# A change to a kernel

A Trainium2 kernel in raw Bass. Each change is traced through the code before it is run; then its result is given, and at the end why.

## The inputs

From the reference program:

~~~python
D_MODEL = 1024
BATCH = 1
SEQ = 256
DEPTH = 2
D_FF = 2816
GDN_HEADS = 8
GDN_DK = 128
GDN_DV = 128
CONV_K = 4
CHUNK = 64
MLA_HEADS = 8
Q_LORA = 384
KV_LORA = 256
QK_NOPE = 128
QK_ROPE = 64
V_HEAD = 128
ROPE_THETA = 10000.0
Q_BLOCK = 128
EPS = 1e-6
N_MOD = 9
GDN_QK = GDN_HEADS * GDN_DK
GDN_V = GDN_HEADS * GDN_DV
GDN_CONV_C = 2 * GDN_QK + GDN_V
MLA_QK = QK_NOPE + QK_ROPE
IN_SIZES = (GDN_CONV_C, GDN_V, GDN_HEADS, GDN_HEADS, Q_LORA, KV_LORA, QK_ROPE, D_MODEL, D_MODEL)
N_IN = GDN_CONV_C + GDN_V + 2 * GDN_HEADS + Q_LORA + KV_LORA + QK_ROPE + 2 * D_MODEL
MEM_LEN = 256
RMS_EPS = 1e-6
NEG_INF = -1e30
FOX_HEAD_DIM = 64
FOX_HEADS = (D_MODEL // 2) // FOX_HEAD_DIM
DIFF_QK_DIM = 64
DIFF_V_DIM = 2 * DIFF_QK_DIM
DIFF_HEADS = (D_MODEL // 2) // DIFF_V_DIM
ATTN_IN_WIDTH = 3 * FOX_HEADS * FOX_HEAD_DIM + FOX_HEADS + DIFF_HEADS * (4 * DIFF_QK_DIM + DIFF_V_DIM)
MLSTM_HEADS = 4
MLSTM_V_DIM = D_MODEL // MLSTM_HEADS
MLSTM_QK_DIM = MLSTM_V_DIM // 2
def setup_inputs(seed=0):
    out = dict(first_inputs(seed))
    for name, value in second_inputs(seed + 1).items():
        if name != "x":
            out[name + "_2"] = value
    return out
def setup_inputs(seed=0):
    import zlib
    import numpy as np
    out = dict(_drawn_inputs(seed))
    spreads = {}
    factors = {'mla_q_lat_gain': 7.07,
     'mla_kv_lat_gain': 3.098,
     'mla_q_norm': 7.186,
     'mla_k_norm': 7.267,
     'mix_norm_2': 4.035,
     'xattn_norm_2': 8.0,
     'mem_norm_2': 8.0,
     'ffn_norm_2': 4.45,
     'diff_lq2_2': 4.779,
     'diff_lk2_2': 8.0,
     'diff_subln_2': 7.915,
     'mlstm_b_i_2': 8.0,
     'mlstm_head_norm_2': 8.0,
     'ffn_conv_b_2': 4.237,
     'final_norm_2': 2.812}
    for name, (base, spread) in spreads.items():
        noise = np.random.default_rng([zlib.crc32(name.encode()), seed]).standard_normal(out[name].shape)
        drawn = base * np.exp(spread * noise) if base else spread * noise
        out[name] = __import__('jax').numpy.asarray(drawn.astype(out[name].dtype))
    for name, factor in factors.items():
        out[name] = (out[name] * factor).astype(out[name].dtype)
    return out
~~~

## The kernel

This version passes the check below. Parts that the changes do not touch are left out, as marked.

~~~python
from contextlib import ExitStack
import math
import numpy as np
import concourse.bass as bass
from concourse import mybir
F32 = mybir.dt.float32
I32 = mybir.dt.int32
ALU = mybir.AluOpType
ACT = mybir.ActivationFunctionType
AXX = mybir.AxisListType.X
P = 128
T = 256
D = 1024
KD = D // P
DEPTH = 2
DFF = 2816
NF = DFF // P
EPS = 1e-6
RING = 7
TPS = 16
NEG = -1e30
GH = 8
MH = 8
FH = 8
# ... lines 25 to 30 stand in the diff
SLABS_2 = 2 * (9 + 4 + 4 + 16 + 33)
SLABS = DEPTH * SLABS_1 + SLABS_2
# ... lines 33 to 40 left out
def columns(table):
    at, out = 0, {}
# ... lines 43 to 45 left out
    return out, at
C1, N1 = columns(_C1)
C2, N2 = columns(_C2)
# ... lines 49 to 55 stand in the diff
        self.before = {n: 0 for n in PER_LAYER}
        self.local = {n: 0 for n in PER_LAYER}
    def enter(self, layer):
# ... lines 59 to 61 left out
        self.layer = layer
# ... lines 63 to 69 left out
        self.layer = None
    def value(self, name, more=0):
        v = self.before[name] + self.local[name] + more
        return v if self.layer is None else self.layer * PER_LAYER[name] + v
    def next(self, name, n=1):
        self.local[name] += n
        return self.value(name)
def build(nc, wstream, xT, memT, pos, par1, par2, pars, const, outT):
    ctx = ExitStack()
    with ctx:
# ... lines 80 to 86 left out
        sq = sb("sq", [P, KD, T])
# ... lines 88 to 92 left out
        mods = sb("mods", [P, 72])
        mulc = sb("mulc", [P, 48])
# ... lines 95 to 100 left out
        small = sb("small", [P, 256])
# ... lines 102 to 105 left out
        psum = ctx.enter_context(nc.psum_tensor("psum", [P, 8, 512], F32))
# ... lines 107 to 109 left out
        ones, ident, upper, rot = K("ones"), K("ident"), K("upper"), K("rot")
        level = [kst[:, CK["levels"][0] + P * s:CK["levels"][0] + P * (s + 1)] for s in range(7)]
        half = [kst[:, CK["half"][0] + P * s:CK["half"][0] + P * (s + 1)] for s in range(2)]
        def C(name, j=0):
            a = C1[name][0] + j
            return p1c[:, a:a + 1]
        def L2(layer, name, j=0):
            a = C2[name][0] + j
            return p2[:, layer, a:a + 1]
        def S(name, j=0):
            a = CS[name][0] + j
            return psm[:, a:a + 1]
        def area(at, *shape):
            n = int(np.prod(shape))
            v = arena[:, at:at + n]
            if len(shape) == 1:
                return v
            names = "abcd"[:len(shape)]
            kw = {m: s for m, s in zip(names, shape)}
            return v.rearrange(f"p ({' '.join(names)}) -> p {' '.join(names)}", **kw)
# ... lines 130 to 132 left out
        qkv = area(0, 24, T)
        zg = area(6144, 8, T)
        gates = area(8192, 16, T)
        lat = area(12288, 6, T)
        ba = area(13824, 2, T)
        TMP = 14336
        MT = area(TMP, 8, P)
# ... lines 140 to 146 stand in the diff
        vn = area(TMP + 8192, 8, P)
        RB = area(TMP + 9216, 4, P)
        ktok = area(TMP + 9728, 4, P)
        SB = area(TMP + 10240, 4, P)
# ... lines 151 to 159 left out
        LB = area(TMP + 6144, 2, 2, 2, T)
# ... lines 161 to 178 left out
        slab_used = sem("slab_used")
        bank_free = sem("bank_free")
        products_for_dve = sem("products_for_dve")
        products_for_act = sem("products_for_act")
        operands_of_dve = sem("operands_of_dve")
        inputs_for_act = sem("inputs_for_act")
        operands_of_act = sem("operands_of_act")
        functions_for_dve = sem("functions_for_dve")
# ... lines 187 to 194 left out
        def col(at, b, n=1):
# ... lines 196 to 230 left out
        def _(sp):
# ... lines 232 to 258 left out
        def _(pe):
            cnt = Count()
            at = [0, 0]
            def slab_wait(i, more=0):
                turn = 16 * (i // RING + 1 + (0 if cnt.layer is not None else at[1]))
                v = turn if cnt.layer is None else cnt.layer * (16 * TURNS_1) + turn
                pe.wait_ge(landed[i % RING], v + more)
            def tile_at(slot, t, n=P):
                return ring[:, slot, t * P:t * P + n]
            def fresh():
                pe.wait_ge(bank_free, cnt.value("bank_free"))
            def linear(nt, kt, rhs, event=None, tps=TPS, burst=False):
                fresh()
                left = nt * kt
                t = 0
                job = 0
                for n in range(nt):
                    if n % 2 == 0:
                        if job >= 3 and not burst:
                            pe.wait_ge(bank_free, cnt.value("bank_free", job - 2))
                        job += 1
                    out = psum[:, (job - 1) % 4, (n % 2) * T:(n % 2 + 1) * T]
                    for k in range(kt):
                        if event and n == 0:
                            pe.wait_ge(sems[event], cnt.next(event))
                        if t == 0:
                            slab_wait(at[0])
                        mm = pe.matmul(out, lhsT=tile_at(at[0] % RING, t), rhs=rhs(k), start=k == 0,
                                       stop=k == kt - 1)
                        t += 1
                        left -= 1
                        if t == tps or left == 0:
                            mm.then_inc(slab_used, 1)
                            at[0] += 1
                            t = 0
                cnt.local["bank_free"] += job
# ... lines 295 to 336 left out
            def tokens_out(nslab, lhs):
                fresh()
                for j in range(nslab):
                    slab_wait(at[0])
                    if j >= 3:
                        pe.wait_ge(bank_free, cnt.value("bank_free", j - 2))
                    for t in range(2):
                        for k in range(KD):
                            mm = pe.matmul(psum[:, j % 4, t * T:(t + 1) * T],
                                           lhsT=lhs(k)[:, t * P:(t + 1) * P],
                                           rhs=ring[:, at[0] % RING, k * T:(k + 1) * T], start=k == 0,
                                           stop=k == KD - 1)
# ... lines 349 to 357 stand in the diff
                for b in range(n512):
                    mm = pe.matmul(psum[:, b], lhsT=ones, rhs=src[:, 2 * b:2 * b + 2].rearrange("p a t -> p (a t)"),
                                   start=True, stop=True)
                mm.then_inc(products_for_act, 1)
            def attention(kind):
                units = heads_plan(kind)
                n = len(units)
                for i in range(n + 2):
# ... lines 366 to 383 left out
                    if 0 <= i - 2 < n:
# ... lines 385 to 395 left out
                        if u["out"]:
                            mm.then_inc(products_for_dve, 1)
                pe.wait_ge(operands_of_dve, cnt.next("operands_of_dve"))
            def rows(src, nh, width):
                for i in range(nh):
                    a = i * width
                    mm = pe.matmul(psum[:, a // 512, a % 512:a % 512 + width],
# ... lines 403 to 412 stand in the diff
                                      ident)
                mm.then_inc(products_for_dve, 1)
                for g in range(2):
                    pe.wait_ge(operands_of_dve, cnt.next("operands_of_dve"))
                    for j in range(4):
                        hh = 4 * g + j
                        mm = pe.matmul(psum[:, j], lhsT=ident[:, hh:hh + 1].broadcast_to((P, P)),
                                       rhs=ba[:, :, :].rearrange("p a t -> p (a t)"), start=True, stop=True)
                    mm.then_inc(products_for_dve, 1)
# ... lines 422 to 449 stand in the diff
                                pe.matmul(psum[:, 2 + u // 4, u % 4 * P:(u % 4 + 1) * P], lhsT=TTI[:, u],
                                          rhs=XB[:, u], start=True, stop=True)
# ... lines 452 to 485 stand in the diff
                norm(3)
                linear(12, 3, lambda k: lat[:, k], event="operands_of_dve", tps=12)
                norm(2)
                linear(8, 2, lambda k: lat[:, 3 + k], event="operands_of_dve", burst=True)
                fresh()
                slab_wait(at[0])
# ... lines 492 to 513 left out
                mm.then_inc(products_for_dve, 1)
# ... lines 515 to 521 stand in the diff
                tokens_out(4, lambda k: memn[:, k])
# ... lines 523 to 528 left out
            pe.wait_ge(bank_free, cnt.next("bank_free", 3))
            with pe.Fori(0, DEPTH) as layer:
# ... lines 531 to 534 left out
                at[0] = 12
# ... lines 536 to 552 stand in the diff
                cnt.leave(("bank_free", "operands_of_dve", "operands_of_act"))
            at[:] = [0, DEPTH * TURNS_1]
            norm(KD)
# ... lines 556 to 561 left out
            rows(fr[:, 0], FH, T).then_inc(products_for_dve, 1)
# ... lines 563 to 565 left out
            pe.wait_ge(operands_of_dve, cnt.next("operands_of_dve"))
# ... lines 567 to 577 stand in the diff
            pe.wait_ge(operands_of_dve, cnt.next("operands_of_dve"))
            for t in range(2):
                pe.transpose(psum[:, 5, t * P:(t + 1) * P], fr[:, 1, t * P:(t + 1) * P], ident)
            rows(fr[:, 0], LH, T).then_inc(products_for_dve, 1)
# ... lines 582 to 584 left out
            for i in range(LH):
                for a in range(2):
                    mm = pe.matmul(psum[:, i // 2, i % 2 * T:(i % 2 + 1) * T], lhsT=ones, rhs=sq[:, 2 * i + a],
                                   start=a == 0, stop=a == 1)
# ... lines 589 to 605 stand in the diff
                act.drain()
                E(std[:], std[:], ACT.Exp, scale=-0.5).then_inc(functions_for_dve, 1)
                if shift is not None:
                    for k in range(kt):
                        act.wait_ge(inputs_for_act, cnt.next("inputs_for_act"))
                        E(dst[:, k], dst[:, k], ACT.Identity, bias=shift(k)).then_inc(operands_of_act, 1)
            def roots(nb, scale, dst, squares=None):
                squares = rs8b if squares is None else squares
# ... lines 614 to 623 left out
            def in_place(dst, func, event="functions_for_dve", scale=1.0, bias=0.0):
                act.wait_ge(inputs_for_act, cnt.next("inputs_for_act"))
                E(dst, dst, func, scale=scale, bias=bias).then_inc(sems[event], 1)
# ... lines 627 to 639 left out
            def attention(kind):
                units = heads_plan(kind)
                n = len(units)
                for i in range(n + 1):
                    if i < n:
                        b = i % 2
                        act.wait_ge(inputs_for_act, cnt.next("inputs_for_act"))
                        for m in range(len(units[i]["maps"])):
                            for t in range(2):
                                src = LB[:, b, m, t]
                                if kind == "mem":
                                    src = psum[:, b * 2, t * T:(t + 1) * T]
# ... lines 652 to 680 left out
            def gelu_gates(layer):
                def one(n, s, i):
                    v = cnt.value("inputs_for_act", s + 1)
                    act.wait_ge(inputs_for_act, v if i is None else i * RING + v)
                    a = C2["cb"][0]
                    bias = p2[:, layer, a + s:a + s + 1] if i is None else p2[:, layer, bass.ds(i * RING + (a + s), 1)]
                    E(gate4[:, 0], gate4[:, 0], ACT.Gelu_apprx_tanh, bias=bias).then_inc(functions_for_dve, 1)
# ... lines 688 to 690 left out
                for s in range(NF // RING * RING, NF):
# ... lines 692 to 698 stand in the diff
                return zero8[:, k:k + 1]
            act.wait_ge(inputs_in, 96)
            act.wait_ge(fills_ready, 1)
            E(cond[:], psm[:, CS["c"][0]:CS["c"][1]], ACT.Silu).then_inc(functions_for_dve, 1)
            act.wait_ge(inputs_for_act, cnt.next("inputs_for_act"))
            E(cosT[:], cosT[:], ACT.Sin)
            E(sinT[:], sinT[:], ACT.Sin).then_inc(functions_for_dve, 1)
            with act.Fori(0, DEPTH) as layer:
                cnt.enter(layer)
                act.wait_ge(inputs_for_act, cnt.next("inputs_for_act"))
                E(C("a_neg"), C("a_neg"), ACT.Exp).then_inc(functions_for_dve, 1)
# ... lines 710 to 721 stand in the diff
                in_place(small[:, NEG_EG:NEG_EG + 16], ACT.Exp)
                for g in range(2):
                    act.wait_ge(inputs_for_act, cnt.next("inputs_for_act"))
                    E(DT, DT, ACT.Exp)
                    E(eg, sq4b[:, :, P:T], ACT.Exp).then_inc(functions_for_dve, 1)
                    for s in range(1, 7):
# ... lines 728 to 733 stand in the diff
                norm(2, None, None)
                cnt.local["slab_used"] += 5
                roots(4, 1.0 / 192, rs8b, sq4b)
# ... lines 737 to 743 stand in the diff
            softplus_tail(fr[:, 0], fr[:, 1])
            attention("fox")
            act.wait_ge(inputs_for_act, cnt.next("inputs_for_act"))
            E(col(LAM, 0, 2), col(LAM, 0, 2), ACT.Exp).then_inc(functions_for_dve, 1)
# ... lines 748 to 765 stand in the diff
            V = nc.vector
            D = dve.drain
            TS, TT, STT = V.tensor_scalar, V.tensor_tensor, V.scalar_tensor_tensor
            at = [0]
# ... lines 770 to 772 left out
            def inverse_root(r=None, m=None, rr=None):
                r = std[:] if r is None else r
                m = ms[:] if m is None else m
                dve.wait_ge(functions_for_dve, cnt.next("functions_for_dve"))
# ... lines 777 to 780 left out
                STT(out=m, in0=m, scalar=-0.5, in1=rr, op0=ALU.mult, op1=ALU.mult)
# ... lines 782 to 790 stand in the diff
                           op1=ALU.mult).then_inc(sems["inputs_for_act" if shifted else "operands_of_dve"], 1)
            def jobs(nt, kt, tps=TPS, per=2):
                for j in range((nt + per - 1) // per):
                    n = min(per, nt - per * j)
                    last = (per * j + n) * kt - 1
                    dve.wait_ge(slab_used, cnt.value("slab_used", last // tps + 1))
                    yield per * j, n, psum[:, j % 4, 0:n * T].rearrange("p (a t) -> p a t", a=n)
                cnt.local["slab_used"] += (nt * kt + tps - 1) // tps
# ... lines 799 to 805 stand in the diff
                        last = TT(x[:, n0:n0 + n], x[:, n0:n0 + n], b, ALU.add)
                    else:
                        for a in range(n):
# ... lines 809 to 814 stand in the diff
                dve.wait_ge(landed[slab % RING], v if i is None else i * 32 + v)
# ... lines 816 to 825 left out
            def swiglu(ada=False):
                step = 2 if ada else 1
                cnt.local["slab_used"] += 0
                def one(s, i):
# ... lines 830 to 838 left out
                    dst = hidden[:, s] if i is None else hidden[:, bass.ds(i * RING + s, 1)].rearrange("p a t -> p (a t)")
# ... lines 840 to 845 left out
                if ada:
                    done = NF // RING * RING
# ... lines 848 to 864 left out
            def conv_taps(dst, src, taps):
                nt = len(taps)
                first = 4 - nt
# ... lines 868 to 882 left out
            def attention(kind, scale):
                units = heads_plan(kind)
                n = len(units)
                def stage(i):
# ... lines 887 to 889 left out
                    for m in range(nm):
                        s = psum[:, b * 2 + m].rearrange("p (a t) -> p a t", a=2)
                        dst = LB[:, b, m]
# ... lines 893 to 968 left out
            def delta_rule():
                U8 = upper.unsqueeze(1).broadcast_to((P, 8, P))
                I8 = ident.unsqueeze(1).broadcast_to((P, 8, P))
                def lev(s):
# ... lines 973 to 981 stand in the diff
                TS(ba[:, 1], ba[:, 1], 0.0, None, ALU.max)
# ... lines 983 to 1003 left out
                for g in range(2):
# ... lines 1005 to 1011 left out
                    last.then_inc(inputs_for_act, 1)
                    dve.wait_ge(functions_for_dve, cnt.next("functions_for_dve"))
                    TT(DT, DT, U8, ALU.mult)
                    TT(qe, qkv[:, 4 * g:4 * g + 4, P:T], eg, ALU.mult)
# ... lines 1016 to 1043 stand in the diff
                    D()
# ... lines 1045 to 1059 stand in the diff
                        bc = BC + 8 + 4 * g + j
# ... lines 1061 to 1072 stand in the diff
                D()
                for k in range(KD):
                    TT(h[:, k], h[:, k], zg[:, k], ALU.mult).then_inc(operands_of_dve, 1)
            def mla():
                norm(lat[:, 0:3], 3, lambda k: C("q_lat_gain", k), lat, shifted=False)
                copy_out(12, 3, lambda a, n: area(a * T, n, T), tps=12)
                norm(lat[:, 3:5], 2, lambda k: C("kv_lat_gain", k), lat[:, 3:5], shifted=False)
                for j in range(4):
                    dve.wait_ge(slab_used, cnt.value("slab_used", 1))
                    V.tensor_copy(kn[:, 2 * j:2 * j + 2], psum[:, j].rearrange("p (a t) -> p a t", a=2)).then_inc(bank_free, 1)
# ... lines 1083 to 1124 left out
                    TT(krs[r, i], kr[r], rs8[r, i], ALU.mult)
# ... lines 1126 to 1132 stand in the diff
                for n0, n, b in jobs(8, KD):
                    V.tensor_copy(xv[:, :, n0 * P:n0 * P + T], b).then_inc(bank_free, 1)
# ... lines 1135 to 1141 stand in the diff
                    V.tensor_copy(cbuf[:, :, 3:3 + T],
                                                  psum[:, s % RING % 4].rearrange("p (a t) -> p a t", a=2)).then_inc(bank_free, 1)
# ... lines 1144 to 1152 left out
                    dst = hidden[:, s] if i is None else hidden[:, bass.ds(i * RING + s, 1)].rearrange("p a t -> p (a t)")
# ... lines 1154 to 1198 left out
            with dve.Fori(0, DEPTH) as layer:
# ... lines 1200 to 1203 left out
                for n in range(12):
                    if n >= 2:
                        dve.wait_ge(slab_used, cnt.value("slab_used", n - 1))
# ... lines 1207 to 1209 left out
                norm(x, KD, lambda k: mulc[:, k:k + 1], h)
# ... lines 1211 to 1217 stand in the diff
                        V.tensor_copy(zg[:, n0 - 24:n0 - 22], b).then_inc(bank_free, 1)
                    else:
                        V.tensor_copy(ba[:, 0], b[:, 0])
                        TS(ba[:, 1], b[:, 1], C("dt"), None, ALU.add).then_inc(bank_free, 1)
                D()
# ... lines 1223 to 1232 stand in the diff
                mla()
                for n0, n, b in jobs(8, KD):
                    v = gates[:, 8 + n0:8 + n0 + n]
                    TT(v, v, b, ALU.mult)
# ... lines 1237 to 1245 stand in the diff
            V.memset(kz, 0.0)
            V.memset(va, 0.0)
            D()
            for n0, n, b in jobs(17, KD):
                if n0 < 8:
                    V.tensor_copy(qa[:, n0:n0 + n], b).then_inc(bank_free, 1)
# ... lines 1252 to 1305 left out
            residual(KD, None)
# ... lines 1307 to 1313 stand in the diff
                    V.tensor_copy(og[:, n0 - 8:n0 - 6], b).then_inc(bank_free, 1)
                else:
                    TS(fr[:, 0], b[:, 0], S("b_i"), None, ALU.add)
                    TS(fr[:, 1], b[:, 1], S("b_f"), None, ALU.add).then_inc(bank_free, 1)
            D()
            D().then_inc(inputs_for_act, 1)
            D().then_inc(inputs_for_act, 1)
# ... lines 1321 to 1338 left out
            TT(sq[:], h[:], h[:], ALU.mult).then_inc(operands_of_dve, 1)
# ... lines 1340 to 1344 left out
                TT(h[:, k], h[:, k], og[:, k], ALU.mult).then_inc(operands_of_dve, 1)
# ... lines 1346 to 1353 stand in the diff
            D().then_inc(result_ready, 1)
# ... lines 1355 to 1361 left out
def slabs_of(*parts, tps=TPS):
    tiles = np.concatenate([p.reshape(-1, P, P) for p in parts])
# ... lines 1364 to 1381 left out
def lay_out(i):
    w = []
    par1, par2 = [], []
    for l in range(DEPTH):
# ... lines 1386 to 1391 left out
        at = np.cumsum([0, 3072, 1024, 8, 8, 384, 256, 64, 1024, 1024])
        qkv, z, b, a, ql, kl, kp, ga, gb = (win[:, at[n]:at[n + 1]] for n in range(9))
# ... lines 1394 to 1414 left out
    for l in range(DEPTH):
        if l == 0:
            win = np.asarray(i["attn_w_in_2"][0])
            at = np.cumsum([0, 512, 512, 512, 8, 512, 512, 512])
# ... lines 1419 to 1422 left out
        else:
            win = np.asarray(i["mlstm_w_in_2"][0])
            at = np.cumsum([0, 1024, 1024, 4, 4, 1024])
# ... lines 1426 to 1487 left out
~~~

## The check

Each version is built for the chip and then run in the instruction-level simulator with its race detector on. The run must end, and the outputs must be finite and agree with the reference within bounds. A version can fail by a data race, a semaphore race, a deadlock, NaN or inf, wrong values, a read of memory that it has not written, or a refusal by the build. The simulator fills memory that was never written with NaN and refuses most reads of bytes that still belong to an earlier tile.

## Change 1, to the kernel above

~~~diff
--- before.py
+++ after.py
@@ -25,6 +25,8 @@
 DH = 4
 LH = 4
 XH = 4
+FILL_NORMS = (32, 24)
+FILL_DECAY, FILL_T, FILL_X = 16, 4, 4
 XSCALE = 1.0 / 16
 LAMBDA_INIT = 0.8 - 0.6 * math.exp(0.0)
 SLABS_1 = 36 + 33 + 17 + 3 + 8 + 4 + 3 + 2 + 4 + 4 + 33
@@ -49,7 +51,7 @@
 CS, NS = columns(_CS)
 CK, NK = columns(_CK)
 PER_LAYER = dict(slab_used=SLABS_1, bank_free=106, products_for_dve=46, products_for_act=30,
-                 operands_of_dve=97, operands_of_act=44, inputs_for_act=52, functions_for_dve=82)
+                 operands_of_dve=107, operands_of_act=52, inputs_for_act=60, functions_for_dve=81)
 class Count:
     def __init__(self):
         self.layer = None
@@ -140,7 +142,7 @@
         TI = area(TMP + 1024, 8, P)
         TTI = area(TMP + 2048, 8, P)
         XB = area(TMP + 3072, 8, P)
-        EB = area(TMP + 4096, 8, P)
+        EBS = [area(TMP + 4096, 8, P), area(TMP + 9216, 8, P)]
         QK = area(TMP + 5120, 8, P)
         DT = area(TMP + 6144, 8, P)
         vtok = area(TMP + 7168, 8, P)
@@ -349,9 +351,12 @@
                     mm.then_inc(slab_used, 1)
                     at[0] += 1
                 cnt.local["bank_free"] += nslab
-            def norm(kt):
-                pe.wait_ge(operands_of_dve, cnt.next("operands_of_dve"))
+            def norm(kt, squared=False):
+                if not squared:
+                    pe.wait_ge(operands_of_dve, cnt.next("operands_of_dve"))
                 for k in range(kt):
+                    if squared and k % 2 == 0:
+                        pe.wait_ge(operands_of_act, cnt.next("operands_of_act"))
                     mm = pe.matmul(psum[:, 7, 0:T], lhsT=ones, rhs=sq[:, k], start=k == 0, stop=k == kt - 1)
                 mm.then_inc(products_for_act, 1)
             def sum_heads(n512, src):
@@ -403,10 +408,31 @@
                                    lhsT=ident[:, i:i + 1].broadcast_to((P, P)), rhs=src, start=True,
                                    stop=True)
                 return mm
+            def filler():
+                total, base, first = 22 * KD, cnt.value("bank_free"), at[0]
+                done = [0]
+                def fill(tiles):
+                    for f in range(done[0], min(done[0] + tiles, total)):
+                        job, n, k = f // TPS, f // KD % 2, f % KD
+                        if f % TPS == 0:
+                            slab_wait(first + job)
+                            if job >= 2:
+                                pe.wait_ge(bank_free, base + (job - 1))
+                        mm = pe.matmul(psum[:, 6 + job % 2, n * T:(n + 1) * T],
+                                       lhsT=tile_at((first + job) % RING, f % TPS), rhs=h[:, k], start=k == 0,
+                                       stop=k == KD - 1)
+                        if f % TPS == TPS - 1:
+                            mm.then_inc(slab_used, 1)
+                    done[0] = min(done[0] + tiles, total)
+                at[0] += 11
+                cnt.local["bank_free"] += 11
+                return fill
             def delta_rule():
-                for _ in range(2):
+                fill = filler()
+                for tiles in FILL_NORMS:
                     pe.wait_ge(operands_of_dve, cnt.next("operands_of_dve"))
                     sum_heads(4, sq)
+                    fill(tiles)
                 pe.wait_ge(operands_of_dve, cnt.next("operands_of_dve"))
                 for a in range(4):
                     mm = pe.transpose(psum[:, 5, a * P:(a + 1) * P], ba[:, a // 2, a % 2 * P:(a % 2 + 1) * P],
@@ -422,28 +448,30 @@
                     for u in range(8):
                         j, c = u // 2, u % 2
                         kk = qkv[:, 8 + 4 * g + j, c * P:(c + 1) * P]
-                        qq = qkv[:, 4 * g + j, c * P:(c + 1) * P]
-                        pe.matmul(psum[:, 4 + u // 4, u % 4 * P:(u % 4 + 1) * P], lhsT=kk, rhs=kk,
-                                  start=True, stop=True)
-                        mm = pe.matmul(psum[:, 6 + u // 4, u % 4 * P:(u % 4 + 1) * P], lhsT=kk, rhs=qq,
+                        mm = pe.matmul(psum[:, 4 + u // 4, u % 4 * P:(u % 4 + 1) * P], lhsT=kk, rhs=kk,
                                        start=True, stop=True)
                     mm.then_inc(products_for_dve, 1)
+                    fill(FILL_DECAY)
                     pe.wait_ge(operands_of_dve, cnt.next("operands_of_dve"))
                     for u in range(8):
+                        pe.transpose(psum[:, u // 4, u % 4 * P:(u % 4 + 1) * P], TTI[:, u], ident)
+                    for u in range(8):
                         j, c = u // 2, u % 2
-                        pe.transpose(psum[:, 6 + u // 4, u % 4 * P:(u % 4 + 1) * P],
-                                     qkv[:, 16 + 4 * g + j, c * P:(c + 1) * P], ident)
-                    for j in range(4):
-                        pe.transpose(psum[:, 5, j * P:(j + 1) * P], qkv[:, 8 + 4 * g + j, 0:P], ident)
-                    for u in range(8):
-                        mm = pe.transpose(psum[:, u // 4, u % 4 * P:(u % 4 + 1) * P], TTI[:, u], ident)
+                        pe.matmul(psum[:, 2 + u // 4, u % 4 * P:(u % 4 + 1) * P],
+                                  lhsT=qkv[:, 8 + 4 * g + j, c * P:(c + 1) * P],
+                                  rhs=qkv[:, 4 * g + j, c * P:(c + 1) * P], start=True, stop=True)
+                        mm = pe.transpose(psum[:, 4 + u // 4, u % 4 * P:(u % 4 + 1) * P],
+                                          qkv[:, 16 + 4 * g + j, c * P:(c + 1) * P], ident)
                     mm.then_inc(products_for_dve, 1)
+                    fill(FILL_T)
                     for s in range(1, 7):
                         pe.wait_ge(operands_of_dve, cnt.next("operands_of_dve"))
                         for u in range(8):
-                            mm = pe.matmul(psum[:, u // 4, u % 4 * P:(u % 4 + 1) * P], lhsT=EB[:, u],
+                            mm = pe.matmul(psum[:, u // 4, u % 4 * P:(u % 4 + 1) * P], lhsT=EBS[s % 2][:, u],
                                            rhs=TI[:, u], start=True, stop=True)
                         mm.then_inc(products_for_act, 1)
+                        fill(FILL_X)
+                        pe.wait_ge(operands_of_dve, cnt.next("operands_of_dve"))
                         pe.wait_ge(operands_of_act, cnt.next("operands_of_act"))
                         for u in range(8):
                             if s < 6:
@@ -452,34 +480,38 @@
                             mm = pe.matmul(psum[:, 4 + u // 4, u % 4 * P:(u % 4 + 1) * P], lhsT=XB[:, u],
                                            rhs=TTI[:, u], start=True, stop=True)
                         mm.then_inc(products_for_dve, 1)
+                        fill(FILL_T)
                     pe.wait_ge(operands_of_dve, cnt.next("operands_of_dve"))
                     for j in range(4):
-                        mm = pe.matmul(psum[:, 0, j * P:(j + 1) * P], lhsT=TTI[:, 2 * j], rhs=RB[:, j],
+                        pe.matmul(psum[:, 0, j * P:(j + 1) * P], lhsT=TTI[:, 2 * j], rhs=RB[:, j],
+                                  start=True, stop=True)
+                    for j in range(4):
+                        mm = pe.transpose(psum[:, 1, j * P:(j + 1) * P], qkv[:, 8 + 4 * g + j, 0:P], ident)
+                    mm.then_inc(products_for_dve, 1)
+                    pe.wait_ge(operands_of_dve, cnt.next("operands_of_dve"))
+                    for j in range(4):
+                        mm = pe.matmul(psum[:, 2, j * P:(j + 1) * P], lhsT=ktok[:, j], rhs=RB[:, j],
                                        start=True, stop=True)
                     mm.then_inc(products_for_dve, 1)
                     pe.wait_ge(operands_of_dve, cnt.next("operands_of_dve"))
                     for j in range(4):
-                        mm = pe.matmul(psum[:, 1, j * P:(j + 1) * P], lhsT=ktok[:, j], rhs=RB[:, j],
-                                       start=True, stop=True)
-                    mm.then_inc(products_for_dve, 1)
-                    pe.wait_ge(operands_of_dve, cnt.next("operands_of_dve"))
-                    for j in range(4):
-                        mm = pe.matmul(psum[:, 2, j * P:(j + 1) * P], lhsT=qkv[:, 8 + 4 * g + j, P:T],
+                        mm = pe.matmul(psum[:, 3, j * P:(j + 1) * P], lhsT=qkv[:, 8 + 4 * g + j, P:T],
                                        rhs=SB[:, j], start=True, stop=True)
                     mm.then_inc(products_for_dve, 1)
                     pe.wait_ge(operands_of_dve, cnt.next("operands_of_dve"))
                     for j in range(4):
-                        mm = pe.matmul(psum[:, 3, j * P:(j + 1) * P], lhsT=TTI[:, 2 * j + 1], rhs=RB[:, j],
+                        mm = pe.matmul(psum[:, 0, j * P:(j + 1) * P], lhsT=TTI[:, 2 * j + 1], rhs=RB[:, j],
                                        start=True, stop=True)
                     mm.then_inc(products_for_dve, 1)
                     pe.wait_ge(operands_of_dve, cnt.next("operands_of_dve"))
                     for u in range(8):
                         j, c = u // 2, u % 2
-                        out = psum[:, 6 + u // 4, u % 4 * P:(u % 4 + 1) * P]
+                        out = psum[:, 4 + u // 4, u % 4 * P:(u % 4 + 1) * P]
                         mm = pe.matmul(out, lhsT=vn[:, u], rhs=QK[:, u], start=True, stop=c == 0)
                         if c == 1:
                             mm = pe.matmul(out, lhsT=SB[:, j], rhs=qe[:, j], start=False, stop=True)
                     mm.then_inc(products_for_dve, 1)
+                fill(22 * KD)
                 pe.wait_ge(operands_of_dve, cnt.next("operands_of_dve"))
                 sum_heads(4, sq)
             def mla():
@@ -515,7 +547,7 @@
                 pe.wait_ge(operands_of_dve, cnt.next("operands_of_dve"))
                 attention("mla")
             def cross(layer):
-                norm(KD)
+                norm(KD, True)
                 linear(8, KD, lambda k: h[:, k], event="operands_of_act")
                 norm(KD)
                 linear(8, KD, lambda k: memn[:, k], event="operands_of_act")
@@ -536,17 +568,15 @@
                 norm(KD)
                 pairs(lambda k: h[:, k], "operands_of_act", ada=True)
                 linear(8, NF, lambda k: hidden[:, k])
-                norm(KD)
+                norm(KD, True)
                 linear(34, KD, lambda k: h[:, k], event="operands_of_act")
-                linear(6, KD, lambda k: h[:, k])
-                linear(16, KD, lambda k: h[:, k])
                 fresh()
                 delta_rule()
                 linear(8, KD, lambda k: h[:, k], event="operands_of_dve")
                 mla()
                 linear(8, KD, lambda k: h[:, k])
                 linear(8, KD, lambda k: gates[:, 8 + k])
-                norm(KD)
+                norm(KD, True)
                 pairs(lambda k: h[:, k], "operands_of_act")
                 linear(8, NF, lambda k: hidden[:, k])
                 assert at[0] == SLABS_1, at[0]
@@ -567,11 +597,11 @@
             sum_heads(2, sq)
             linear(8, KD, lambda k: h[:, k], event="operands_of_dve")
             cross(0)
-            norm(KD)
+            norm(KD, True)
             pairs(lambda k: h[:, k], "operands_of_act")
             pe.wait_ge(operands_of_dve, cnt.next("operands_of_dve"))
             linear(8, NF, lambda k: hidden[:, k])
-            norm(KD)
+            norm(KD, True)
             linear(18, KD, lambda k: h[:, k], event="operands_of_act")
             tokens_out(4, lambda k: h[:, k])
             fresh()
@@ -589,17 +619,21 @@
             mm.then_inc(products_for_act, 1)
             linear(8, KD, lambda k: h[:, k], event="operands_of_dve")
             cross(1)
-            norm(KD)
+            norm(KD, True)
             pairs(lambda k: h[:, k], "operands_of_act")
             pe.wait_ge(operands_of_dve, cnt.next("operands_of_dve"))
             linear(8, NF, lambda k: hidden[:, k])
-            norm(KD)
+            norm(KD, True)
             assert at[0] == SLABS_2, at[0]
         @block.scalar
         def _(act):
             cnt = Count()
             E = nc.scalar.activation
-            def norm(kt, shift, dst):
+            def norm(kt, shift, dst, squared=False):
+                if squared:
+                    for k in range(0, kt, 2):
+                        act.wait_ge(inputs_for_act, cnt.next("inputs_for_act"))
+                        E(sq[:, k:k + 2], x[:, k:k + 2], ACT.Square).then_inc(operands_of_act, 1)
                 act.wait_ge(products_for_act, cnt.next("products_for_act"))
                 E(std[:], psum[:, 7, 0:T], ACT.Ln, bias=epsc[:, 0:1], scale=1.0 / (kt * P))
                 E(ms[:], psum[:, 7, 0:T], ACT.Identity, bias=epsc[:, 0:1], scale=1.0 / (kt * P))
@@ -692,7 +726,7 @@
                     one(s, s, None)
                 cnt.local["inputs_for_act"] += NF
             def cross(layer):
-                norm(KD, zeros, h)
+                norm(KD, zeros, h, True)
                 norm(KD, zeros, memn)
                 attention("mem")
             def zeros(k):
@@ -710,12 +744,11 @@
                 cnt.local["slab_used"] += 12
                 norm(KD, lambda k: mods[:, k:k + 1], h)
                 swiglu_gate(ada=True)
-                norm(KD, lambda k: mods[:, 24 + k:25 + k], h)
+                norm(KD, lambda k: mods[:, 24 + k:25 + k], h, True)
                 conv_silu(12)
                 softplus_tail(ba[:, 1], std[:])
                 in_place(ba[:, 0], ACT.Sigmoid)
                 in_place(zg, ACT.Silu)
-                in_place(gates, ACT.Sigmoid)
                 cnt.local["slab_used"] += 17 + 3 + 8
                 roots(4, 1.0, sq4b)
                 roots(4, 1.0, sq4b)
@@ -728,6 +761,7 @@
                         act.wait_ge(products_for_act, cnt.next("products_for_act"))
                         E(XB.rearrange("p (b a) t -> p b (a t)", a=4), psum[:, 0:2, :], ACT.Identity
                           ).then_inc(operands_of_act, 1)
+                in_place(gates, ACT.Sigmoid)
                 roots(4, 1.0 / P, sq4b)
                 cnt.local["slab_used"] += 4
                 norm(3, None, None)
@@ -737,7 +771,7 @@
                 roots(4, 1.0 / 192, rs8b, sq4b)
                 attention("mla")
                 cnt.local["slab_used"] += 8
-                norm(KD, lambda k: mods[:, 48 + k:49 + k], h)
+                norm(KD, lambda k: mods[:, 48 + k:49 + k], h, True)
                 swiglu_gate()
                 cnt.leave(("slab_used", "products_for_act", "inputs_for_act"))
             norm(KD, zeros, h)
@@ -748,18 +782,18 @@
             attention("diff")
             roots(2, 1.0 / P, sq4b[:, 0:2])
             cross(0)
-            norm(KD, zeros, h)
+            norm(KD, zeros, h, True)
             gelu_gates(0)
-            norm(KD, zeros, h)
+            norm(KD, zeros, h, True)
             conv_silu(4)
             softplus_tail(fr[:, 1], std[:])
             in_place(og, ACT.Sigmoid)
             attention("mlstm")
             roots(2, 1.0 / 256, sq4b[:, 0:2])
             cross(1)
-            norm(KD, zeros, h)
+            norm(KD, zeros, h, True)
             gelu_gates(1)
-            norm(KD, None, None)
+            norm(KD, None, None, True)
         @block.vector
         def _(dve):
             cnt = Count()
@@ -782,9 +816,10 @@
                 D()
                 STT(out=r, in0=m, scalar=1.5, in1=r, op0=ALU.add, op1=ALU.mult)
                 D()
-            def norm(src, kt, gain, dst, shifted=True):
-                D()
-                TT(sq[:, 0:kt], src[:, 0:kt], src[:, 0:kt], ALU.mult).then_inc(operands_of_dve, 1)
+            def norm(src, kt, gain, dst, shifted=True, squared=False):
+                if not squared:
+                    D()
+                    TT(sq[:, 0:kt], src[:, 0:kt], src[:, 0:kt], ALU.mult).then_inc(operands_of_dve, 1)
                 inverse_root()
                 for k in range(kt):
                     STT(out=dst[:, k], in0=src[:, k], scalar=gain(k), in1=std[:], op0=ALU.mult,
@@ -799,7 +834,7 @@
             def copy_out(nt, kt, dst, tps=TPS):
                 for n0, n, b in jobs(nt, kt, tps):
                     V.tensor_copy(dst(n0, n), b).then_inc(bank_free, 1)
-            def residual(nt_kt, gcol):
+            def residual(nt_kt, gcol, squares=True):
                 D()
                 for n0, n, b in jobs(KD, nt_kt):
                     if gcol is None:
@@ -809,6 +844,8 @@
                             last = STT(out=x[:, n0 + a], in0=b[:, a], scalar=mulc[:, gcol + n0 + a:gcol + n0 + a + 1],
                                        in1=x[:, n0 + a], op0=ALU.mult, op1=ALU.add)
                     last.then_inc(bank_free, 1)
+                    if squares:
+                        D().then_inc(inputs_for_act, 1)
                 D()
             def ada_products(slab, b, i=None, far=1):
                 v = cnt.layer * (16 * TURNS_1) + 16 * (slab // RING + 1)
@@ -973,9 +1010,19 @@
                     return level[s].unsqueeze(1).broadcast_to((P, 8, P))
                 def two(b):
                     return psum[:, b:b + 2, :].rearrange("p b (a t) -> p (b a) t", a=4)
-                for t, s in ((0, float(P) ** -0.5), (8, 1.0)):
+                first, moved = cnt.value("slab_used"), [0]
+                def evacuate(tiles):
+                    before = moved[0] // TPS
+                    moved[0] = min(moved[0] + tiles, 22 * KD)
+                    for job in range(before, moved[0] // TPS):
+                        dve.wait_ge(slab_used, first + (job + 1))
+                        dst = lat[:, 2 * job:2 * job + 2] if job < 3 else gates[:, 2 * job - 6:2 * job - 4]
+                        V.tensor_copy(dst, psum[:, 6 + job % 2].rearrange("p (a t) -> p a t", a=2)
+                                      ).then_inc(bank_free, 1)
+                for n, (t, s) in enumerate(((0, float(P) ** -0.5), (8, 1.0))):
                     v = qkv[:, t:t + 8]
                     TT(sq[:], v, v, ALU.mult).then_inc(operands_of_dve, 1)
+                    evacuate(FILL_NORMS[n])
                     inverse_root(sq[:], ms8, rs8)
                     STT(out=v, in0=v, scalar=s, in1=sq[:], op0=ALU.mult, op1=ALU.mult)
                     D()
@@ -1016,28 +1063,33 @@
                     D()
                     dve.wait_ge(products_for_dve, cnt.next("products_for_dve"))
                     TT(MT, two(4), DT, ALU.mult)
-                    TT(QK, two(6), DT, ALU.mult)
                     D()
                     TT(MT.rearrange("p (j c) t -> p j (c t)", c=2), MT.rearrange("p (j c) t -> p j (c t)", c=2),
                        rows[:, :, T:2 * T], ALU.mult)
                     D()
-                    TT(EB, MT, lev(0), ALU.mult)
-                    D()
-                    TT(TTI, I8, EB, ALU.subtract).then_inc(operands_of_dve, 1)
+                    TT(EBS[0], MT, lev(0), ALU.mult)
+                    TT(EBS[1], MT, lev(1), ALU.mult)
+                    D()
+                    TT(TTI, I8, EBS[0], ALU.subtract).then_inc(operands_of_dve, 1)
+                    evacuate(FILL_DECAY)
                     dve.wait_ge(products_for_dve, cnt.next("products_for_dve"))
-                    V.tensor_copy(TI, two(0))
-                    V.tensor_copy(vtok, two(6))
-                    V.tensor_copy(ktok, psum[:, 5, :].rearrange("p (a t) -> p a t", a=4))
-                    TT(EB, MT, lev(1), ALU.mult).then_inc(operands_of_dve, 1)
+                    V.tensor_copy(TI, two(0)).then_inc(operands_of_dve, 1)
+                    TT(QK, two(2), DT, ALU.mult)
+                    V.tensor_copy(vtok, two(4)).then_inc(operands_of_dve, 1)
+                    evacuate(FILL_T)
                     for s in range(1, 7):
+                        if s < 6:
+                            D()
+                            TT(EBS[(s + 1) % 2], MT, lev(s + 1), ALU.mult)
+                        evacuate(FILL_X)
+                        D()
                         dve.wait_ge(products_for_dve, cnt.next("products_for_dve"))
                         if s < 6:
-                            TT(TI, TI, two(2), ALU.subtract)
-                            TT(EB, MT, lev(s + 1), ALU.mult)
-                            D()
+                            TT(TI, TI, two(2), ALU.subtract).then_inc(operands_of_dve, 1)
                             TT(TTI, TTI, two(4), ALU.subtract).then_inc(operands_of_dve, 1)
                         else:
                             TT(TTI, TTI, two(4), ALU.subtract)
+                        evacuate(FILL_T)
                     for j in range(4):
                         bc = BC + 4 * g + j
                         last = TS(RB[:, j], vtok[:, 2 * j], small[:, bc:bc + 1], None, ALU.mult)
@@ -1045,15 +1097,16 @@
                     D().then_inc(operands_of_dve, 1)
                     dve.wait_ge(products_for_dve, cnt.next("products_for_dve"))
                     V.tensor_copy(vn[:, 0:8:2], psum[:, 0, :].rearrange("p (a t) -> p a t", a=4))
+                    V.tensor_copy(ktok, psum[:, 1, :].rearrange("p (a t) -> p a t", a=4))
                     for j in range(4):
                         last = TS(RB[:, j], psum[:, 0, j * P:(j + 1) * P], DT[:, 2 * j, P - 1:P], None, ALU.mult)
                     last.then_inc(operands_of_dve, 1)
                     dve.wait_ge(products_for_dve, cnt.next("products_for_dve"))
-                    V.tensor_copy(SB, psum[:, 1, :].rearrange("p (a t) -> p a t", a=4)).then_inc(operands_of_dve, 1)
+                    V.tensor_copy(SB, psum[:, 2, :].rearrange("p (a t) -> p a t", a=4)).then_inc(operands_of_dve, 1)
                     dve.wait_ge(products_for_dve, cnt.next("products_for_dve"))
                     for j in range(4):
                         ng = NEG_EG + 8 + 4 * g + j
-                        STT(out=RB[:, j], in0=psum[:, 2, j * P:(j + 1) * P], scalar=small[:, ng:ng + 1],
+                        STT(out=RB[:, j], in0=psum[:, 3, j * P:(j + 1) * P], scalar=small[:, ng:ng + 1],
                             in1=vtok[:, 2 * j + 1], op0=ALU.mult, op1=ALU.add)
                     D()
                     for j in range(4):
@@ -1061,12 +1114,16 @@
                         last = TS(RB[:, j], RB[:, j], small[:, bc:bc + 1], None, ALU.mult)
                     last.then_inc(operands_of_dve, 1)
                     dve.wait_ge(products_for_dve, cnt.next("products_for_dve"))
-                    V.tensor_copy(vn[:, 1:8:2], psum[:, 3, :].rearrange("p (a t) -> p a t", a=4)).then_inc(operands_of_dve, 1)
+                    V.tensor_copy(vn[:, 1:8:2], psum[:, 0, :].rearrange("p (a t) -> p a t", a=4)).then_inc(operands_of_dve, 1)
                     dve.wait_ge(products_for_dve, cnt.next("products_for_dve"))
-                    to_o = V.tensor_copy(h[:, 4 * g:4 * g + 4].rearrange("p a t -> p (a t)").rearrange("p (b t) -> p b t", b=2), psum[:, 6:8, :])
+                    to_o = V.tensor_copy(h[:, 4 * g:4 * g + 4].rearrange("p a t -> p (a t)").rearrange("p (b t) -> p b t", b=2), psum[:, 4:6, :])
                     if g == 0:
                         to_o.then_inc(operands_of_dve, 1)
                     D()
+                evacuate(22 * KD)
+                cnt.local["slab_used"] += 11
+                D()
+                D().then_inc(inputs_for_act, 1)
                 TT(sq[:], h[:], h[:], ALU.mult).then_inc(operands_of_dve, 1)
                 inverse_root(sq[:], ms8, rs8)
                 STT(out=h[:], in0=h[:], scalar=C("out_gain"), in1=sq[:], op0=ALU.mult, op1=ALU.mult)
@@ -1126,7 +1183,7 @@
                 D().then_inc(operands_of_dve, 1)
                 attention("mla", 192.0 ** -0.5)
             def cross(layer):
-                norm(x, KD, lambda k: L2(layer, "xattn", k), h)
+                norm(x, KD, lambda k: L2(layer, "xattn", k), h, squared=True)
                 copy_out(8, KD, lambda a, n: xq[:, a:a + n])
                 norm(memx, KD, lambda k: L2(layer, "mem", k), memn)
                 copy_out(8, KD, lambda a, n: xk[:, a:a + n])
@@ -1135,7 +1192,7 @@
                 attention("mem", XSCALE)
                 residual(KD, None)
             def conv_ffn(layer):
-                norm(x, KD, lambda k: L2(layer, "ffn", k), h)
+                norm(x, KD, lambda k: L2(layer, "ffn", k), h, squared=True)
                 def one(s, i):
                     v = cnt.value("slab_used", s + 1)
                     dve.wait_ge(slab_used, v if i is None else i * RING + v)
@@ -1211,7 +1268,7 @@
                 swiglu(ada=True)
                 modulation([1, 2], 5)
                 residual(NF, 24)
-                norm(x, KD, lambda k: mulc[:, 8 + k:9 + k], h)
+                norm(x, KD, lambda k: mulc[:, 8 + k:9 + k], h, squared=True)
                 conv_layer(12, lambda j, n: C("conv", 24 * j + n), qkv)
                 for n0, n, b in ((n0 + 24, n, b) for n0, n, b in jobs(10, KD)):
                     if n0 < 32:
@@ -1223,10 +1280,7 @@
                 D().then_inc(inputs_for_act, 1)
                 D().then_inc(inputs_for_act, 1)
                 D().then_inc(inputs_for_act, 1)
-                copy_out(6, KD, lambda a, n: lat[:, a:a + n])
-                copy_out(16, KD, lambda a, n: gates[:, a:a + n])
-                D().then_inc(inputs_for_act, 1)
-                dve.wait_ge(functions_for_dve, cnt.next("functions_for_dve", 12 + 4))
+                dve.wait_ge(functions_for_dve, cnt.next("functions_for_dve", 12 + 3))
                 delta_rule()
                 for n0, n, b in jobs(8, KD):
                     TT(gates[:, n0:n0 + n], gates[:, n0:n0 + n], b, ALU.mult).then_inc(bank_free, 1)
@@ -1237,9 +1291,9 @@
                     D()
                     TT(v, v, gates[:, n0:n0 + n], ALU.add).then_inc(bank_free, 1)
                 residual(KD, 32)
-                norm(x, KD, lambda k: mulc[:, 16 + k:17 + k], h)
+                norm(x, KD, lambda k: mulc[:, 16 + k:17 + k], h, squared=True)
                 swiglu()
-                residual(NF, 40)
+                residual(NF, 40, squares=False)
                 cnt.leave(("slab_used", "products_for_dve", "functions_for_dve"))
             D().then_inc(first_stack_done, 1)
             norm(x, KD, lambda k: L2(0, "mix", k), h)
@@ -1307,7 +1361,7 @@
             dve.wait_ge(mem_in, 16)
             cross(0)
             conv_ffn(0)
-            norm(x, KD, lambda k: L2(1, "mix", k), h)
+            norm(x, KD, lambda k: L2(1, "mix", k), h, squared=True)
             conv_layer(4, lambda j, n: S("mconv", 8 * j + n), qkv)
             for n0, n, b in ((n0 + 8, n, b) for n0, n, b in jobs(10, KD)):
                 if n0 < 16:
@@ -1346,8 +1400,6 @@
             residual(KD, None)
             cross(1)
             conv_ffn(1)
-            D()
-            TT(sq[:], x[:], x[:], ALU.mult).then_inc(operands_of_dve, 1)
             inverse_root()
             for k in range(KD):
                 scaled(h[:, k], x[:, k], S("final", k), std[:])
~~~

### Trace

1. Hunks in diff order, no judgement:
   - Fill constants are added: (32, 24), 16, 4, 4.
   - PER_LAYER changes: operands_of_dve 97 to 107, operands_of_act 44 to 52, inputs_for_act 52 to 60, functions_for_dve 82 to 81.
   - EB becomes two buffers, `EBS`, at TMP+4096 and TMP+9216.
   - PE `norm` can wait on operands_of_act instead.
   - PE `filler` is new: banks 6 and 7, 11 slabs, rhs h.
   - PE `delta_rule` moves its products to banks 0 to 5 and adds fill calls and one wait per level.
   - PE `linear(6)` and `linear(16)` go; several norms become squared.
   - ACT `norm` can write sq by Square. `in_place(gates, ACT.Sigmoid)` moves behind both groups of the delta rule.
   - DVE `norm` can skip squares, `residual` adds inputs_for_act increments, and `evacuate` copies banks 6/7 into lat and gates.
   - DVE's wait of 12 + 4 becomes 12 + 3, and two `copy_out` calls go.

2. Does EBS[1] overlay live data? It spans TMP+9216 to TMP+10240, exactly RB (512) plus ktok (512); SB starts at 10240. EBS[1] serves s = 1, 3, 5. Its last PE read is at s = 5, and RB is written after the products_for_dve wait of s = 6. ktok is now copied after the following product. In g = 1, EBS[1] is written after PE's last uses of ktok and RB were waited for. The overlay closes.

3. Level loop.
   - s = 1: PE reads EBS[1] and TI after `V.tensor_copy(TI, two(0)).then_inc(operands_of_dve, 1)`; EBS[1] was written before the TTI increment. Its second wait is the vtok increment, behind which QK and vtok have left banks 2 to 5. DVE writes EBS[0] meanwhile, which PE is not reading.
   - s = 3: DVE writes EBS[0] for s = 4. PE's last read of it, at s = 2, lies before the products_for_dve already waited for.
   - s = 6: no new EBS is made, and TTI is drained through `D().then_inc` before PE uses it.
   - From s = 2 on, banks 0 and 1 are refilled only after the ACT copy signalled operands_of_act. Closed.

4. Counts. operands_of_dve: six extra waits in each of two groups make +12, two squared norms make -2, net +10, so 107. The increments match: per group one more at vtok and five more for TI. inputs_for_act: residuals 24 and 32 add four each, +8, so 60; the gates increment is moved, not dropped. operands_of_act: two squared norms of four Squares, +8, so 52. These agree.

5. Can fill and evacuate deadlock? There are 22 × 8 = 176 tiles, 11 jobs. The first call (32) completes jobs 0 and 1. The second (24) opens job 2 with bank_free base+1 and job 3 with base+2, both given by evacuate(32). The decay call reaches tile 71 and opens job 4 with base+3, the evacuation of job 2. A middle call of four opens at most one job, whose bank was evacuated in an earlier stage. The last calls cap at 176. slab_used `first + (job + 1)` goes from first+1 to first+11, and bank_free still receives 11. No cycle; the two banks alternate.

6. Does h stay intact for the filler? The cumulative tiles are 56 before the groups, then 16 + 4 + 6 × 8 = 68 in g = 0, reaching 124. DVE then runs `to_o = V.tensor_copy(h[:, 4 * g:4 * g + 4]...` into h[:, 0:4]. In g = 1, PE continues with `rhs=h[:, k]`. Tiles 124 to 127 use k = 4 to 7, still intact. Tiles 128 to 175 use k = 0 to 7, so output tiles 16 to 21 take the delta output in k = 0 to 3. They land in gates[:, 10:16]. to_o waited for PE's products and increments operands_of_dve before g = 1, so these accesses are ordered: this is a certain wrong input to the sigmoid gates, not a race.

7. Does functions_for_dve balance at 81? The passing code had 82 increments by ACT and 82 waits by DVE. ACT's new norm still gives one increment. `in_place(gates, ACT.Sigmoid)` keeps its default `event="functions_for_dve"`, so it still increments. No printed ACT functions increment is removed, so ACT still makes 82 per layer. DVE loses one by 12 + 3 and gains none.

8. Follow that at the output norm in layer 0. Let F be the count after g = 1, with all earlier DVE waits matched. DVE signals inputs_for_act, then runs `TT(sq[:], h[:], h[:], ALU.mult).then_inc(operands_of_dve, 1)` and `inverse_root(sq[:], ms8, rs8)`, whose wait is `cnt.next("functions_for_dve")`, value F+1. ACT's order is gates Sigmoid, F+1, then `roots(4, 1.0 / P, sq4b)`, F+2. The DVE wait is met by the Sigmoid. The ACT root has not finished then, and PE's `sum_heads(4, sq)` may still be reading sq.

9. Is there another ordering for those bytes? roots writes its result through sq4b, and inverse_root consumes it as sq; the earlier uses pair the same two names. The following STTs read and rewrite sq and ms8. The printed waits between TT(sq) and those accesses are only the functions wait; the interior of inverse_root is partly left out but unchanged. The Trainium skill's architecture overview says engines run in parallel and are ordered only by semaphores. ACT being FIFO orders Sigmoid before roots; it does not order roots before DVE. The access is unordered.

10. Later places. DVE's wait values stay one short for the rest of the layer, so mla's roots and the norms are read early too. In layer 1, the base of 81 against 82 real increments keeps the shift. Removed `copy_out` waits are replaced by evacuate's slab_used waits. The residuals that feed squared norms signal four pairs, and `squares=False` fits the end of the loop, where the next norm is ordinary.

11. Weighing. Two faults stand: gates tiles from an overwritten h, visible only in the final comparison, and DVE entering inverse_root one ACT increment early, against roots on sq and its squares. The second is missing ordering on every schedule, and the race detector meets it in layer 0 before any output is compared. The forecast is a data race.

Verdict before the run: it fails with a data race (chance of passing: 3 in 100).

### Result

The version failed with a data race.

~~~text
RaceCondition: Single-core race (core 0)
WRITE(sq) without proper synchronization with prior op READ(sq) which is PE instruction #1485, but this WRITE is only synchronized with PE instructions through #1484.
Prior Instruction I-1993 :  PE Matmult wait:S[operands_of_dve]>=R[PE_tmp_1990] out=[dt.float32@psum_set:[[4096, 128], [1, 512]]] in=[dt.float32@sq_set:[[2048, 128], [1, 512]], dt.float32@kst_set:[[2689, 128], [1, 128]]] start_tensor_calc=True stop_tensor_calc=True tile_size=(128, 128) tile_position=(0, 0) 
Current Instruction I-7719 : DVE TensorScalarPtr out=[dt.float32@sq_set:[[2048, 128], [1, 2048]]] in=[dt.float32@arena_set+14336:[[26200, 128], [1, 2048]], 1.5, dt.float32@sq_set:[[2048, 128], [1, 2048]]] op0=AluOpType.add reverse0=False op1=AluOpType.mult reverse1=False apply_transpose=False is_tensor_scalar_addr=False is_scalar_tensor_tensor=True is_tensor_tensor_scan=False negate_second_output=False 
~~~

## Trying a fix

Step 8 found it: I-7719 is `inverse_root`'s write of `sq`, released by the gates Sigmoid while PE #1485, a `sum_heads` matmul in I-1993, still reads `sq`. DVE needs that 82nd wait. Step 6's overwritten `h` needs all 176 tiles filled during g = 0.

~~~diff
--- before.py
+++ after.py
@@ -27,5 +27,5 @@
 XH = 4
 FILL_NORMS = (32, 24)
-FILL_DECAY, FILL_T, FILL_X = 16, 4, 4
+FILL_DECAY, FILL_T, FILL_X = 16, 8, 8
 XSCALE = 1.0 / 16
 LAMBDA_INIT = 0.8 - 0.6 * math.exp(0.0)
@@ -52,5 +52,5 @@
 CK, NK = columns(_CK)
 PER_LAYER = dict(slab_used=SLABS_1, bank_free=106, products_for_dve=46, products_for_act=30,
-                 operands_of_dve=107, operands_of_act=52, inputs_for_act=60, functions_for_dve=81)
+                 operands_of_dve=107, operands_of_act=52, inputs_for_act=60, functions_for_dve=82)
 class Count:
     def __init__(self):
@@ -1126,4 +1126,5 @@
                 D().then_inc(inputs_for_act, 1)
                 TT(sq[:], h[:], h[:], ALU.mult).then_inc(operands_of_dve, 1)
+                dve.wait_ge(functions_for_dve, cnt.next("functions_for_dve"))
                 inverse_root(sq[:], ms8, rs8)
                 STT(out=h[:], in0=h[:], scalar=C("out_gain"), in1=sq[:], op0=ALU.mult, op1=ALU.mult)
~~~

The Sigmoid's increment gets its own wait, so `inverse_root` waits for the roots and the layer closes at 82. Fills are now 32 + 24 + 16 + 7 × 8 + 6 × 8 = 176, complete before g = 0's `to_o`. Each call of 8 opens at most one job, whose bank an earlier stage evacuated, so no cycle arises. The remaining risk is a race on `sq` or `x` from the squared norms, beside left-out lines; passing looks likely. Chance of passing: 83 in 100.

The patched version passed the check.

The run confirms the patch as a whole; on a chip it was not run. It cures the fault and adds no more order than `inverse_root` needs, since ACT runs the Sigmoid before the root. The larger fills give up the filler's overlap with g = 1. The constants hunk was not tested alone, so step 6's effect on the outputs is not proven. The message says that I-7719's write and the read by PE #1485, which is I-1993 itself, are unordered; it does not say that they overlapped. The try asks for more tiles than step 6's fault needs: only the first 172 must be issued before g = 0's `to_o`, since tiles 172 to 175 read h[:, 4:8], which stays intact until g = 1's `to_o`. No printed line checks that the constants reach this.

## Why change 1 failed

A wait for a count orders its engine only behind the increments that bring that count, here the Sigmoid's and those before it, not the root's. Engines run in parallel and are ordered only by semaphores, as the Trainium skill's architecture overview states. Before the change the Sigmoid's increment was counted in 12 + 4, ahead of `delta_rule()`. A chip could be harmed: DVE could overwrite `sq` before `sum_heads` has read it, or use it before the root is ready.

The trace in hindsight. Step 8, resting on step 7, decided it. Step 10's "keeps the shift" holds only for the first part of layer 1: that layer starts one wait short, and its own Sigmoid makes that two, 162 against 164 after both layers. Step 9's caveat about the left-out lines of `inverse_root` is met by the message, which reports a printed STT. Step 6's fault is shown by no run, but the code settles it: those of tiles 128 to 175 with k below 4 read h[:, 0:4] after g = 0's `to_o`. The patched version lacks it, since the last tile is issued before the products that g = 0's `to_o` waits for.

To carry over. When a signalling instruction moves past other signals of the same semaphore, list producer increments and consumer waits in order, and check that no wait can be met before its intended producer's increment. When matmuls are deferred as filler, check also that nothing overwrites any part of their operand before the last tile that reads that part.
